# A change to a kernel

A Trainium2 kernel in Tile. Each change is traced through the code before it is run; then its result is given, and at the end why.

## The inputs

From the reference program:

~~~python
D_MODEL = 1024
BATCH = 1
SEQ = 1024
DEPTH = 2
DEC_BATCH = 1
DEC_SEQ = 32
PAST_LEN = 256
CHUNK = 64
N_MIXERS = 2
N_SGU_LAYERS = (DEPTH + 1) // 2
N_POOL_LAYERS = DEPTH // 2
D_SGU = 2 * D_MODEL
SGU_GROUPS = 8
SGU_GROUP_DIM = D_SGU // SGU_GROUPS
SGU_LEN = 128
POOL_WINDOWS = (2, 4, 8, 16)
POOL_GROUPS = len(POOL_WINDOWS)
POOL_GROUP_DIM = D_MODEL // POOL_GROUPS
POOL_MAX_W = max(POOL_WINDOWS)
POOL_STATE = POOL_MAX_W - 1
D_FF = 4 * D_MODEL
N_MOD = 6
EPS = 1e-6
kernel_name = "hybrid_sgu_pool_stream_encoder_step"
_drawn_inputs = setup_inputs
def setup_inputs(seed: int = 0) -> dict:
    key = jax.random.key(seed)
    ks = jax.random.split(key, 20)
    f32 = jnp.float32
    nrm = lambda k, shape, s=1.0: (jax.random.normal(k, shape, f32) * s)
    return {
        "x_prompt": nrm(ks[0], (BATCH, SEQ, D_MODEL)),
        "x_sample": nrm(ks[1], (DEC_BATCH, DEC_SEQ, D_MODEL)),
        "cache_pool": nrm(ks[2], (N_POOL_LAYERS, DEC_BATCH, POOL_STATE, D_MODEL)),
        "c_prompt": nrm(ks[3], (BATCH, D_MODEL)),
        "c_sample": nrm(ks[4], (DEC_BATCH, D_MODEL)),
        "g_norm": 1.0 + nrm(ks[5], (DEPTH, 4, D_MODEL), 0.05),
        "w_ada": nrm(ks[6], (DEPTH, D_MODEL, N_MOD * D_MODEL), 0.5 * D_MODEL ** -0.5),
        "b_ada": nrm(ks[7], (DEPTH, N_MOD * D_MODEL), 0.02),
        "sgu_w_in": nrm(ks[8], (N_SGU_LAYERS, D_MODEL, 2 * D_SGU), D_MODEL ** -0.5),
        "sgu_g_v": 1.0 + nrm(ks[9], (N_SGU_LAYERS, D_SGU), 0.05),
        "sgu_w_s": nrm(ks[10], (N_SGU_LAYERS, SGU_GROUPS, SGU_LEN, SGU_LEN), SGU_LEN ** -0.5),
        "sgu_b_s": 1.0 + nrm(ks[11], (N_SGU_LAYERS, SGU_GROUPS, SGU_LEN), 0.1),
        "sgu_w_out": nrm(ks[12], (N_SGU_LAYERS, D_SGU, D_MODEL), D_SGU ** -0.5),
        "pool_w_grp": nrm(ks[13], (N_POOL_LAYERS, POOL_GROUPS, POOL_GROUP_DIM, POOL_GROUP_DIM), POOL_GROUP_DIM ** -0.5),
        "pool_scale": 1.0 + nrm(ks[14], (N_POOL_LAYERS, D_MODEL), 0.1),
        "ffn_w_up": nrm(ks[15], (DEPTH, D_MODEL, D_FF), D_MODEL ** -0.5),
        "ffn_w_down": nrm(ks[16], (DEPTH, D_FF, D_MODEL), D_FF ** -0.5),
    }
def setup_inputs(seed=0):
    import zlib
    import numpy as np
    out = dict(_drawn_inputs(seed))
    spreads = {}
    factors = {}
    for name, (base, spread) in spreads.items():
        noise = np.random.default_rng([zlib.crc32(name.encode()), seed]).standard_normal(out[name].shape)
        drawn = base * np.exp(spread * noise) if base else spread * noise
        out[name] = __import__('jax').numpy.asarray(drawn.astype(out[name].dtype))
    for name, factor in factors.items():
        out[name] = (out[name] * factor).astype(out[name].dtype)
    return out
~~~

## The kernel

This version passes the check below. Parts that the changes do not touch are left out, as marked.

~~~python
from collections import deque
from contextlib import ExitStack
import concourse.bass as bass
import concourse.tile as tile
from concourse import mybir
from concourse.masks import make_identity
from concourse._compat import with_exitstack
F32 = mybir.dt.float32
F32R = mybir.dt.float32r
AF = mybir.ActivationFunctionType
ALU = mybir.AluOpType
AX = mybir.AxisListType
P = 128
D = 1024
KB = D // P
SEQ = 1024
DEC = 32
SGU = 2048
FF = 4096
# ... lines 20 to 26 stand in the diff
WINDOWS = (2, 4, 8, 16)
@with_exitstack
def tile_stream_encoder_step(
    ctx: ExitStack,
# ... lines 31 to 53 left out
):
    nc = tc.nc
    act = nc.scalar.activation
    mm = nc.tensor.matmul
    time = {"pe": 0.0, "dve": 0.0}
    def tick(us):
        time["pe"] += us
        time["dve"] = max(time["dve"], time["pe"] - 4.0)
# ... lines 62 to 69 left out
    tt = on_dve(nc.vector.tensor_tensor, 0.16, 930.0)
    stt = on_dve(nc.vector.scalar_tensor_tensor, 0.16, 840.0)
    ts = on_dve(nc.vector.tensor_scalar, 0.1, 930.0)
    def pool(name, **kw):
        return ctx.enter_context(tc.tile_pool(name=name, bufs=1, reuse_waits="tile", **kw))
    const = pool("const")
    work = pool("work")
    psum = pool("psum", space=bass.MemoryType.PSUM)
    dram = pool("dram", space=bass.MemoryType.DRAM)
    ncol = [p + s for _, p, s in TILES]
    segs = [
        [(0, p, 0)] + ([(p, s, 1)] if s else []) for _, p, s in TILES
# ... lines 82 to 96 stand in the diff
    pick = const.tile([P, 36], F32, name="pick")
    nc.vector.memset(pick, 0.0)
    nc.vector.memset(pick[:, 3:4], 1.0)
    inv = const.tile([P, 16], F32, name="inv")
    epsT = const.tile([P, 1], F32, name="eps")
    nc.vector.memset(epsT, EPS * D / P)
    for i in range(16):
# ... lines 104 to 112 stand in the diff
        return psum.tile([P, 512], F32, tag="pd", bufs=3, name=name)
# ... lines 114 to 122 stand in the diff
        return work.tile(shape, F32, tag="x3", bufs=3, name=name)
    def t_raw(name):
        return work.tile([P, 1024], F32, tag="raw", bufs=RAW_SLOTS, name=name)
    rows = [
# ... lines 127 to 135 left out
    vec_rows = [t_m(f"row{i}") for i in range(3)]
    vecs = [
        const.tile([P, sum(k for _, k in parts)], F32, name=f"vec{i}")
        for i, parts in enumerate(rows)
    ]
    def load_vectors(i, part):
# ... lines 142 to 149 left out
    def turn_conditions():
# ... lines 151 to 154 left out
        pt = ps_ms("csilT")
# ... lines 156 to 158 left out
    def turn_vectors():
        for raw, v in zip(vec_rows, vecs):
            n = v.shape[1]
            pt = ps_ms("rowT")
# ... lines 163 to 170 left out
    ssx = const.tile([P, 9], F32, name="ssx")
# ... lines 172 to 223 left out
        gs, _ = mixes[n]
# ... lines 225 to 242 left out
        l, c, _ = passes[n]
# ... lines 244 to 258 left out
    every = list(range(NT))
# ... lines 260 to 265 left out
    passes += [(1, c, [NT - 1]) for c in (6, 7)]
    rest = []
    def some_ada(n):
        for _ in range(min(n, len(rest))):
            add, l, j = rest.pop(0)
            add(l, j)
    for b in range(3):
        add_x(b)
    for q in range(4):
        for j in (8 + 2 * q, 9 + 2 * q, 2 * q, 2 * q + 1):
# ... lines 276 to 285 stand in the diff
    some_ada(8)
    for p in range(2, 4):
        w_vpiece(p)
        some_ada(8)
# ... lines 290 to 296 left out
    for n, (l, c, tiles) in enumerate(passes):
# ... lines 298 to 300 left out
        elif len(tiles) > 1:
# ... lines 302 to 304 left out
    wpos = {k: i for i, k in enumerate(worder)}
    wdone = set()
    raws = {}
    loads = {}
    state = {"issued": 0, "next": 0, "raw": 0, "used": 0, "folds": 0}
    deferred = []
# ... lines 311 to 323 stand in the diff
            kind, key, ap, shape = stream[k]
            if in_raw(k):
                if state["raw"] == RAW_SLOTS:
                    return
                state["raw"] += 1
                r = t_raw(f"raw{k}")
            elif kind == "x":
                r = x_rows[key // 3][:, key % 3] if key < 8 else junk[:, :, P : 2 * P]
            else:
                r = work.tile([P, 1024], F32, tag="W", bufs=W_SLOTS, name=f"raw{k}")
            if kind == "x":
                nr = P if key < 8 else DEC
                i = (nc.scalar if key == 2 else nc.sync).dma_start(
                    r[:nr], ap.rearrange("t (k n) -> t k n", n=P)
# ... lines 338 to 343 left out
    def do_w(key, r):
        wh = work.tile([P, 1024], F32R, tag="W", bufs=W_SLOTS, name="wh_" + "_".join(map(str, key)))
        wl = work.tile([P, 1024], F32R, tag="W", bufs=W_SLOTS, name="wl_" + "_".join(map(str, key)))
# ... lines 347 to 354 left out
    def ada_finish(l, sl, view):
# ... lines 356 to 358 left out
        tt(out=m, in0=view, in1=b.unsqueeze(3).broadcast_to([P, nk // 2, 2, NV]), op=ALU.add)
        which, k0 = sl // 4, 2 * (sl % 4)
        slot = {1: (0, 0), 2: (1, 1), 4: (2, 2), 5: (3, 3)}.get(which)
        if slot is not None:
            cf, gi = slot
# ... lines 364 to 404 left out
    def do_ada(l, sl, q, r, w):
        nq = w // 128
        if q == 0:
            aas = [
                work.tile([P, 512], F32, tag="aa", bufs=2, name=f"aa{l}_{sl}_{w}_{i}")
# ... lines 410 to 461 left out
    def defer(step, us=None):
        at = 0.0 if us is None else max(time["pe"], time["dve"]) + us
        deferred.append((at, step))
    def run_deferred(force=False):
        n = len(deferred)
        while n > 0 and (force or deferred[0][0] <= time["pe"]):
            deferred.pop(0)[1]()
            n -= 1
    def x_squares(b, r):
        nr = P if b < 8 else DEC
        act(
# ... lines 473 to 483 stand in the diff
            for i in range(4):
                k = half * 4 + i
# ... lines 486 to 492 stand in the diff
            else:
                act(out=dst, in_=src, func=AF.Copy)
    x_turns = deque()
    def do_x(b, r):
# ... lines 497 to 499 left out
        else:
            x_turns.append(lambda: x_turn(b, r))
# ... lines 502 to 509 left out
    def stream_step():
        k = state["next"]
        kind, key, ap, shape = stream[k]
# ... lines 513 to 533 left out
    def stream_waits():
        kind, key = stream[state["next"]][:2]
# ... lines 536 to 539 left out
        return kind in ("ada", "wide") and time["dve"] > time["pe"] + 0.5
# ... lines 541 to 558 left out
    def pull(force=False):
# ... lines 560 to 570 left out
        try:
            step = next(f[1])
# ... lines 573 to 593 left out
    def spread(t, ss, tag, out, dg):
        npr, nsm = TILES[t][1], TILES[t][2]
        blk = [(c * P, P) for c in range(npr // P)] + ([(npr, nsm)] if nsm else [])
        nb = len(blk)
        ms, r0, q = t_st(f"ms_{tag}"), t_st(f"r0_{tag}"), t_st(f"q_{tag}")
        ts(ms[:, :nb], ss[:, :nb], 1.0 / D, EPS, op0=ALU.mult, op1=ALU.add)
        act(out=r0[:, :nb], in_=ms[:, :nb], func=AF.Sqrt)
        nc.vector.reciprocal(out=r0[:, :nb], in_=r0[:, :nb])
        tt(out=q[:, :nb], in0=r0[:, :nb], in1=r0[:, :nb], op=ALU.mult)
        stt(out=q[:, :nb], in0=q[:, :nb], scalar=-0.5, in1=ms[:, :nb], op0=ALU.mult, op1=ALU.mult)
        stt(out=r0[:, :nb], in0=q[:, :nb], scalar=1.5, in1=r0[:, :nb], op0=ALU.add, op1=ALU.mult)
        yield False
        pb = ps_ms(f"pb_{tag}")
        for b, (c0, w) in enumerate(blk):
            act(out=dg[:w, c0 : c0 + w], in_=ident[:w, :w], func=AF.Copy, scale=r0[:w, b : b + 1])
        for b, (c0, w) in enumerate(blk):
            mm(pb[:, c0 : c0 + w], ones[:w, :], dg[:w, c0 : c0 + w], start=True, stop=True)
        out.append(pb)
        yield False
    class Stat:
        def __init__(self, t, tag, split=True):
# ... lines 615 to 621 stand in the diff
                out=sq[:, k, :] if w == 1 else sq[:, k : k + 2, :],
                in_=A(self.t, k) if w == 1 else src,
                func=AF.Square,
            )
            if w == 1:
                for j in [k - 1] if k < 7 else [6, 7] if self.split else [6]:
                    if j == 1 and not self.split:
                        stt(
                            out=sq[:, 0, :],
                            in0=sq[:, 0, :],
                            scalar=epsT,
                            in1=sq[:, j, :],
                            op0=ALU.add,
                            op1=ALU.add,
                        )
                    elif j > 0:
                        tt(out=sq[:, 0, :], in0=sq[:, 0, :], in1=sq[:, j, :], op=ALU.add)
            else:
                for j in [k - 2] if k < 6 else [4, 6]:
                    if j > 0:
                        tt(out=sq[:, 0:2, :], in0=sq[:, 0:2, :], in1=sq[:, j : j + 2, :], op=ALU.add)
                if k == 6:
# ... lines 644 to 650 stand in the diff
                stt(
                    out=b,
                    in0=sq[:, 0, :],
                    scalar=epsT,
                    in1=a.bitcast(F32),
                    op0=ALU.add,
                    op1=ALU.subtract,
                )
        def finish(self, out):
            n = self.n
            yield 1.2
            pn = ps_ms(f"pn_{self.tag}")
            for i, x in enumerate(self.parts):
# ... lines 664 to 670 stand in the diff
            stt(out=q, in0=pn[:, :n], scalar=-0.5 / D, in1=q, op0=ALU.mult, op1=ALU.mult)
            stt(out=r, in0=q, scalar=1.5, in1=r, op0=ALU.add, op1=ALU.mult)
            out.append(r)
            yield False
    def residual(st, l, cf, tag, out, store=True, stat=True):
        t = st.t
        n = ncol[t]
        xos = {}
        def load(k2):
            xos[k2] = t_x(f"xo_{tag}_{k2}", [P, 2, n])
            nc.sync.dma_start(xos[k2], xd[t][:, 2 * k2 : 2 * k2 + 2, :])
        got = []
        yield from st.finish(got)
        r = got[0]
        st2 = Stat(t, tag + "x")
        for half in range(2):
            for k2 in (2 * half, 2 * half + 1):
                load(k2)
            for k2 in (2 * half, 2 * half + 1):
                for k in (2 * k2, 2 * k2 + 1):
                    for c0, w, v in segs[t]:
                        a = A(t, k, c0, w)
                        stt(
                            out=a,
                            in0=a,
                            scalar=coef[:, l, cf, v, k : k + 1],
                            in1=r[:, c0 : c0 + w],
                            op0=ALU.mult,
# ... lines 699 to 711 stand in the diff
        got = []
# ... lines 713 to 720 stand in the diff
        for part in parts:
            xs = []
            for k, c0, w, v in part:
                x = A(t, k, c0, w)
                a = t_m(f"mt{t}_{k}_{v}")[:, :w] if keep else x
                stt(
                    out=a,
                    in0=x,
                    scalar=coef[:, l, cf, v, k : k + 1],
                    in1=r[:, c0 : c0 + w],
                    op0=ALU.mult,
                    op1=ALU.mult,
                )
                xs.append(a)
            for a, (k, c0, w, v) in zip(xs, part):
                b = mod[:, l, sh * 8 + k, v : v + 1]
                act(out=hh[t][:, k, c0 : c0 + w], in_=a, func=AF.Identity, bias=b, scale=1.0)
            for a, (k, c0, w, v) in zip(xs, part):
                stt(
                    out=hl[t][:, k, c0 : c0 + w],
                    in0=a,
                    scalar=mod[:, l, sh * 8 + k, v : v + 1],
                    in1=hh[t][:, k, c0 : c0 + w].bitcast(F32),
                    op0=ALU.add,
                    op1=ALU.subtract,
                )
# ... lines 747 to 766 stand in the diff
        if b < 8:
            t, c0, m = min(b // 3, 2), (b - 3 * min(b // 3, 2)) * P, P
        else:
            t, c0, m = 2, 256, DEC
        for k in ks:
            wh, wl = need_w(("v", p, k // 2))
            o = (k % 2) * 512
            if b == 8:
                a = hs[k // 4][:, k % 4, :]
                tick(0.46)
                mm(ps[: 2 * m, :], a, wh[:, o : o + 512], start=k == 0, stop=False)
                mm(ps[: 2 * m, :], a, wl[:, o : o + 512], start=False, stop=k == KB - 1)
# ... lines 779 to 781 left out
            tick(0.69)
            a_h = hh[t][:, k, c0 : c0 + m]
            a_l = hl[t][:, k, c0 : c0 + m]
            mm(ps[:m, :], a_h, wh[:, o : o + 512], start=k == 0, stop=False)
# ... lines 786 to 801 left out
    def stream_to(kind, key):
        k = max(i for i, s in enumerate(stream) if s[0] == kind and s[1] == key)
        while state["next"] <= k:
            stream_step()
        run_deferred()
    early_ps = [(ps_dn if b < 3 else ps_up)(f"pv0_{b}") for b in range(5)]
    h0, h1, h2 = (first_norm(t) for t in range(NT))
    def early_mm(bs, q):
        wh, wl = witem[("v", 0, q)]
        for second in (False, True):
            for b in bs:
                t, c0 = b // 3, b % 3 * P
                tick(0.46 if second else 0.92)
                for k in range(2):
                    kb = 2 * q + k
# ... lines 817 to 833 left out
    with tc.manual_schedule():
        load_vectors(2, slice(0, 2))
        issue()
        load_vectors(2, slice(2, 4))
        load_vectors(0, slice(0, 1))
        load_vectors(1, slice(0, 1))
        turn_conditions()
        stream_to("x", 1)
        turn_vectors()
        stream_to("x", 2)
# ... lines 844 to 846 left out
        stream_to("w", ("v", 0, 0))
        pe_folds.pop(0)()
        for q in range(4):
            next(h0)
            if q == 0:
# ... lines 852 to 862 stand in the diff
            if q < 3:
                conditions(q + 1)
                stream_to("w", ("v", 0, q + 1))
                early_mm((3,), q)
                pe_folds.pop(0)()
                early_mm((4,), q)
                if q == 2:
# ... lines 870 to 876 stand in the diff
        ps = ps_ms("pv0_5")
        v_mm(ps, 0, 5, range(KB))
        next(h2)
        early_end((0,))
        stream_to("w", ("v", 1, 1))
        early_end((1, 2))
        stream_to("w", ("v", 1, 2))
        early_end((3,))
        stream_to("w", ("v", 1, 3))
        early_end((4,))
        statistics(h2)
        v_end(ps, 0, 5)
        for _ in h2:
# ... lines 890 to 901 stand in the diff
    def v_rms(t):
        c = slice(3 * t, 3 * t + 3)
        x, m, q = rv[:, c], rms[:, c, 0], rms[:, c, 1]
        nc.vector.tensor_reduce(out=x, in_=ssqv[:, c, :], op=ALU.add, axis=AX.X)
        ts(m, x, 1.0 / SGU, EPS, op0=ALU.mult, op1=ALU.add)
        act(out=x, in_=m, func=AF.Sqrt)
        nc.vector.reciprocal(out=x, in_=x)
        tt(out=q, in0=x, in1=x, op=ALU.mult)
        stt(out=q, in0=q, scalar=-0.5, in1=m, op0=ALU.mult, op1=ALU.mult)
        stt(out=x, in0=q, scalar=1.5, in1=x, op0=ALU.add, op1=ALU.mult)
    v_order = [(1, b) for b in range(6)] + [(p, b) for p in range(2) for b in range(6, 9)]
    v_order += [(p, b) for p in range(2, 4) for b in range(9)]
    time["dve"] = time["pe"] + 8.0
    for p, b in v_order:
        ps = ps_dn(f"pv{p}_{b}")
        v_mm(ps, p, b, range(KB))
# ... lines 918 to 924 stand in the diff
    def sgu_state():
        for q in range(4):
            vs = t_x(f"vst{q}", [P, 512])
            nc.sync.dma_start(vs[:DEC, :], vd[SEQ : SEQ + DEC, q * 512 : (q + 1) * 512])
            gb = t_x(f"gvb{q}", [P, 512])
            nc.sync.dma_start(
                gb[:DEC, :], sgu_g_v[0, q * 512 : (q + 1) * 512].partition_broadcast(DEC)
            )
            stt(
                out=vs[:DEC, :],
                in0=vs[:DEC, :],
                scalar=rv[:DEC, 8:9],
                in1=gb[:DEC, :],
                op0=ALU.mult,
                op1=ALU.mult,
            )
            nc.sync.dma_start(state_sgu_sample[0, 0, :, q * 512 : (q + 1) * 512], vs[:DEC, :])
            yield False
    fillers.append(("state", sgu_state()))
    fold_lag[0] = 0.3
    pending = []
# ... lines 946 to 966 stand in the diff
    sgu = sgu_stack.enter_context(tc.tile_pool(name="sgu", bufs=1, reuse_waits="tile"))
    def sgu_group(g):
        wt = sgu.tile([P, P], F32, tag="wt", bufs=2, name=f"wt{g}")
        nc.sync.dma_start(wt, sgu_w_s[0, g])
        bb = sgu.tile([P, P], F32, tag="bs", bufs=2, name=f"bs{g}")
        nc.scalar.dma_start(bb, sgu_b_s[0, g].partition_broadcast(P))
        def turn():
            pt = ps_ms(f"wsT{g}")
            nc.tensor.transpose(pt[:, :P], wt, ident)
            nc.vector.tensor_copy(wt, pt[:, :P])
            nc.vector.memset(wt[64:P, 0:64], 0.0)
        return wt, bb, [turn]
    def sgu_item(p, t, mix, after):
        gs, tiles = mixes[p]
        last = t == tiles[-1]
        n = ncol[t]
        col0, npr, nsm = TILES[t]
        nch = npr // P
        hid = []
        vls, wrs = {}, {}
        def inputs(g):
            vl = vls[g] = t_x(f"vl{g}_{t}", [P, 3, 256])
            nc.sync.dma_start(
                vl[:, :nch, :],
# ... lines 991 to 999 stand in the diff
                turn.pop()()
            wr = wrs[g] = t_m(f"wr{g}_{t}")
            for c in range(nch):
                b = col0 // P + c
                ts(wr[:, c * P : (c + 1) * P], wt, rv[:, b : b + 1], None, op0=ALU.mult)
            if nsm:
                ts(wr[:nsm, npr : npr + nsm], wt[:nsm, :nsm], rv[:nsm, 8:9], None, op0=ALU.mult)
        us = []
        def up(g, k):
# ... lines 1009 to 1021 stand in the diff
            sps = []
            tick(0.48 * nch + 0.2)
            for k in range(2):
                sp = ps_dn(f"psp{g}_{t}_{k}")
                sps.append(sp)
                for c in range(nch):
                    mm(
                        sp[:, c * P : (c + 1) * P],
                        vl[:, c, k * P : (k + 1) * P],
                        wr[:, c * P : (c + 1) * P],
                        start=True,
                        stop=True,
                    )
# ... lines 1035 to 1050 stand in the diff
                    op0=ALU.mult,
                    op1=ALU.add,
# ... lines 1053 to 1069 stand in the diff
                terms = []
# ... lines 1071 to 1078 stand in the diff
                if after is not None:
                    st.square(d)
                if last and d % 4 == 3:
                    for g in gs:
# ... lines 1083 to 1086 left out
        for j in range(4):
            up(gs[j // 2], j % 2)
# ... lines 1089 to 1093 left out
        pending.append(down)
    def ffn_item(p, t, after):
        l, c, tiles = passes[p]
        last = t == tiles[-1]
        n = ncol[t]
# ... lines 1099 to 1113 stand in the diff
                wh, wl = need_w(("dn", p, d // 2))
                terms = []
# ... lines 1116 to 1123 stand in the diff
                if after is not None:
                    st.square(d)
                    if l == 1 and t == NT - 1:
                        scale_last(d)
# ... lines 1128 to 1130 left out
                if last and d % 2 == 1:
# ... lines 1132 to 1135 left out
        for j in range(4):
            up(j)
# ... lines 1138 to 1140 left out
        pending.append(down)
# ... lines 1142 to 1150 left out
        for c0, w, v in segs[t]:
            a = A(t, d, c0, w)
            act(out=a, in_=a, func=AF.Copy, scale=coef[:, 1, 3, v, d : d + 1])
    def turn_last(d):
        half = d // 4
        for i, (c0, _, _) in enumerate(LAST):
# ... lines 1157 to 1162 left out
    def mix_to_ffn(st, l):
# ... lines 1164 to 1167 left out
        if l == 1 and t == NT - 1:
            yield 0.5
            for i, (c0, r0, nr) in enumerate(LAST):
                for half in range(2):
                    pt = ps_ms(f"xt{i}_{half}")
                    tick(0.5)
                    for k in range(4):
                        nc.tensor.transpose(
                            pt[:, k * P : (k + 1) * P], A(t, 4 * half + k, c0, P), ident
                        )
                    xt = t_x(f"xt{i}_{half}", [P, 512])
                    act(out=xt[r0 : r0 + nr, :], in_=pt[r0 : r0 + nr, :], func=AF.Copy)
                    d = slice(half * 512, half * 512 + 512)
                    nc.sync.dma_start(xtd[r0 : r0 + nr, i, d], xt[r0 : r0 + nr, :])
                    yield False
        need_ada(l, 4)
        yield from modulate(out[0], l, 2, 3)
    def to_ffn0(st):
        fillers.append((f"ffn0_{st.t}", mix_to_ffn(st, 0)))
    for p, (gs, tiles) in enumerate(mixes):
        mix = {g: sgu_group(g) for g in gs}
        for t in tiles:
# ... lines 1190 to 1195 stand in the diff
        n = ncol[t]
        npr, nsm = TILES[t][1], TILES[t][2]
        def run():
            need_ada(0, 5)
            out = []
            yield from residual(st, 0, 3, f"r2_0_{t}", out)
            need_ada(1, 1)
            got = []
            yield from out[0].finish(got)
# ... lines 1205 to 1211 stand in the diff
                    pt = ps_ms(f"cacheT{half}")
                    for i in range(4):
                        k = half * 4 + i
                        nc.tensor.transpose(
                            pt[:, i * 16 : i * 16 + 15], cr[:15, i * P : (i + 1) * P], ident[:15, :15]
                        )
                    nc.vector.tensor_copy(
                        pool_ext["e"][:, half * 4 : half * 4 + 4, 1:16],
                        pt[:, :64].rearrange("p (a b) -> p a b", a=4)[:, :, 0:15],
                    )
                nc.vector.memset(pool_ext["e"][:, :, 0:1], 0.0)
                yield False
            for k in range(KB):
                for c0, w, v in segs[t]:
                    a = A(t, k, c0, w)
                    stt(
# ... lines 1228 to 1231 left out
                        op0=ALU.mult,
                        op1=ALU.mult,
                    )
                    dst = a if v == 0 else pool_ext["e"][:, k, 16 : 16 + w]
                    act(
                        out=dst,
                        in_=a,
                        func=AF.Identity,
                        bias=mod[:, 1, k, v : v + 1],
# ... lines 1241 to 1290 stand in the diff
                        tt(
                            out=cur[:, :, HALO : HALO + win],
                            in0=cur[:, :, HALO : HALO + win],
                            in1=inv[:, 0:win].unsqueeze(1).broadcast_to([P, 2, win]),
                            op=ALU.mult,
                        )
                        tt(
                            out=dst[:, :, 0:win],
                            in0=cur[:, :, HALO : HALO + win],
                            in1=hsrc[:, :, 0:win],
                            op=ALU.subtract,
                        )
                    o = win if first else 0
                    stt(
                        out=dst[:, :, o:],
                        in0=body[:, :, o:],
                        scalar=1.0 / win,
                        in1=hsrc[:, :, o:],
# ... lines 1309 to 1312 left out
            sp = Stat(t, f"rp_{t}")
# ... lines 1314 to 1344 left out
    def to_out(st):
        t = st.t
        col0, npr, nsm = TILES[t]
# ... lines 1348 to 1352 left out
        def last():
            turn_last(KB - 2)
            pn = ps_dn("pn_last")
            nb = len(LAST)
# ... lines 1357 to 1390 left out
        def run():
# ... lines 1392 to 1397 left out
            for c0, w, dst in blocks:
                tick(1.0)
                yo = t_raw(f"yo{t}_{c0}")
                for half in range(2):
                    pt = ps_ms(f"yT{t}_{c0}_{half}")
# ... lines 1403 to 1424 left out
def kernel(**inputs):
# ... lines 1426 to 1434 left out
    for name in _INS:
        a = _np.ascontiguousarray(inputs[name])
        arrays[f"in_{name}_dram"] = a
        args.append(
            nc.dram_tensor(
# ... lines 1440 to 1442 left out
    for i, (shape, dtype) in enumerate(_OUTS):
        dt = _mybir.dt.from_np(_np.dtype(dtype))
        args.append(nc.dram_tensor(f"out_{i}_dram", shape, dt, kind="ExternalOutput").ap())
# ... lines 1446 to 1449 left out
~~~

## The check

Each version is built for the chip and then run in the instruction-level simulator with its race detector on. The run must end, and the outputs must be finite and agree with the reference within bounds. A version can fail by a data race, a semaphore race, a deadlock, NaN or inf, wrong values, a read of memory that it has not written, or a refusal by the build. The simulator fills memory that was never written with NaN and refuses most reads of bytes that still belong to an earlier tile. Tile gives a tile its slot at its first write; tiles of one tag take their slots in the order in which the code first writes them, while other ready work may be reordered; a deadlock over slots is found when the kernel is built.

## Change 1, to the kernel above

~~~diff
--- before.py
+++ after.py
@@ -20,7 +20,9 @@
 EPS = 1e-6
 HALO = 16
 NV = 2
-TILES = [(0, 384, 0), (384, 384, 0), (768, 256, DEC)]
+TILES = [(0, 384, 0), (384, 384, DEC), (768, 256, 0)]
+WIDE = 384 + DEC
+X_ORDER = (0, 1, 2, 3, 4, 5, 8, 6, 7)
 NT = len(TILES)
 W_SLOTS = 16
 RAW_SLOTS = 3
@@ -82,15 +84,16 @@
     ]
     hh = [None] * NT
     hl = [None] * NT
-    acc = [const.tile([P, KB, HALO + n], F32, name=f"acc{t}") for t, n in enumerate(ncol)]
+    both = [None]
+    acc = [const.tile([P, KB, n], F32, name=f"acc{t}") for t, n in enumerate(ncol)]
     xd = [dram.tile([P, KB, n], F32, name=f"xd{t}") for t, n in enumerate(ncol)]
     vd = dram.tile([SEQ + DEC, SGU], F32, name="vd")
-    LAST = [(0, 0, P), (P, 0, P), (ncol[-1] - P, P - DEC, DEC)]
+    LAST = [(0, 0, P), (P, 0, P)]
     xtd = dram.tile([P, len(LAST), D], F32, name="xtd")
     ident = const.tile([P, P], F32, name="ident")
     make_identity(nc, ident)
     onesr = const.tile([P, P], F32R, name="ones")
-    one = work.tile([P, 384], F32, tag="c", bufs=3, name="one")
+    one = work.tile([P, WIDE], F32, tag="c", bufs=2, name="one")
     nc.vector.memset(one[:, :P], 1.0)
     nc.vector.tensor_copy(onesr, one[:, :P])
     ones = onesr.bitcast(F32)
@@ -104,9 +107,14 @@
         nc.vector.memset(inv[:, i : i + 1], 1.0 / (i + 1))
     def A(t, kb, c0=0, w=None):
         w = ncol[t] - c0 if w is None else w
-        return acc[t][:, kb, HALO + c0 : HALO + c0 + w]
+        return acc[t][:, kb, c0 : c0 + w]
     def room(part, t, name, dtype=F32):
         return work.tile([P, KB, ncol[t]], dtype, tag=f"h{part}{t}", bufs=1, name=name)
+    def double_room(name, dtype=F32):
+        return work.tile([P, KB, 2, ncol[-1]], dtype, tag="hd", bufs=1, name=name)
+    def halves(x):
+        y = x.rearrange("p k h n -> p (k h n)").rearrange("p (h m) -> p h m", h=2)
+        return y[:, 0], y[:, 1]
     def ps_up(name):
         return psum.tile([P, 512], F32, tag="pu", bufs=2, name=name)
     def ps_dn(name):
@@ -114,9 +122,9 @@
     def ps_ms(name):
         return psum.tile([P, 512], F32, tag="pm", bufs=3, name=name)
     def t_m(name):
-        return work.tile([P, 384], F32, tag="m", bufs=3, name=name)
+        return work.tile([P, WIDE], F32, tag="m", bufs=3, name=name)
     def t_c(name):
-        return work.tile([P, 384], F32, tag="c", bufs=3, name=name)
+        return work.tile([P, WIDE], F32, tag="c", bufs=2, name=name)
     def t_st(name):
         return work.tile([P, 4], F32, tag="st", bufs=6, name=name)
     def t_x(name, shape):
@@ -276,10 +284,10 @@
             add_ada(0, j)
         add_w(*v_item(0, q))
         if q == 0:
-            for b in range(3, 6):
+            for b in (3, 4, 5, 8):
                 add_x(b)
     first_ada = len(stream)
-    for b in range(6, 9):
+    for b in (6, 7):
         add_x(b)
     w_vpiece(1)
     rest += [(add_ada, 0, j) for j in range(16, 40)] + [(add_wide, 0, j) for j in range(40, 48)]
@@ -311,13 +319,13 @@
     def in_raw(k):
         kind, key = stream[k][:2]
         return kind != "x" and not (kind == "ada" and k < first_ada)
+    last_rows, junk = halves(double_room("x_last"))
+    junk = junk.rearrange("p (k n) -> p k n", k=KB)
     x_rows = [
-        room("h", t, f"x_rows{t}")
-        .rearrange("p k n -> p (k n)")[:, : ncol[t] // P * D]
-        .rearrange("p (b k n) -> p b k n", k=KB, n=P)
-        for t in range(NT)
+        room("h", t, f"x_rows{t}").rearrange("p k n -> p (k n)")[:, : ncol[t] // P * D]
+        for t in range(NT - 1)
     ]
-    junk = room("l", NT - 1, "xsq")
+    x_rows = [x.rearrange("p (b k n) -> p b k n", k=KB, n=P) for x in (*x_rows, last_rows)]
     def issue():
         while state["issued"] < len(stream):
             k = state["issued"]
@@ -473,11 +481,10 @@
             out=junk[:nr, :, :P],
             in_=r[:nr],
             func=AF.Square,
-            accum_out=ssx[:nr, b : b + 1],
+            accum_out=ssx[:nr, X_ORDER.index(b) : X_ORDER.index(b) + 1],
         )
     def x_turn(b, r):
-        t = min(b // 3, 2)
-        c0 = (b - 3 * t) * P
+        t, c0 = (b // 3, b % 3 * P) if b < 8 else (1, 384)
         nr = P if b < 8 else DEC
         for half in range(2):
             pt = ps_ms(f"xT{b}_{half}")
@@ -486,7 +493,7 @@
                 nc.tensor.transpose(
                     pt[:, i * nr : (i + 1) * nr], r[:nr, k, :], ident[:nr, :nr]
                 )
-            dst = acc[t][:, half * 4 : half * 4 + 4, HALO + c0 : HALO + c0 + nr]
+            dst = acc[t][:, half * 4 : half * 4 + 4, c0 : c0 + nr]
             src = pt[:, : 4 * nr].rearrange("p (a b) -> p a b", a=4)
             if half == 0 or t == 0:
                 nc.vector.tensor_copy(dst, src)
@@ -615,7 +622,11 @@
             self.t, self.tag, self.n, self.split = t, tag, ncol[t], split
         def square(self, k, src=None):
             if k == 0:
-                self.sq = room("l", self.t, f"sq_{self.tag}")
+                if self.t < NT - 1:
+                    self.sq = room("l", self.t, f"sq_{self.tag}")
+                else:
+                    x = halves(double_room(f"sq_{self.tag}"))[1]
+                    self.sq = x.rearrange("p (k n) -> p k n", k=KB)
             sq = self.sq
             w = 1 if src is None else 2
             act(
@@ -644,7 +655,8 @@
                     tt(out=sq[:, 0, :], in0=sq[:, 0, :], in1=sq[:, 1, :], op=ALU.add)
             if k + w == KB and self.split:
                 self.parts = [
-                    work.tile([P, 384], F32R, tag=g, bufs=3, name=f"s{g}_{self.tag}") for g in "cm"
+                    work.tile([P, WIDE], F32R, tag=g, bufs=b, name=f"s{g}_{self.tag}")
+                    for g, b in (("c", 2), ("m", 3))
                 ]
                 a, b = (x[:, : self.n] for x in self.parts)
                 act(out=a, in_=sq[:, 0, :], func=AF.Identity, bias=epsT)
@@ -664,7 +676,7 @@
                 mm(pn[:, :n], onesr, x[:, :n], start=i == 0, stop=i == 1)
             tick(0.4)
             q = t_m(f"q_{self.tag}")[:, :n]
-            r = work.tile([P, 384], F32, tag="rr", bufs=2, name=f"r_{self.tag}")[:, :n]
+            r = work.tile([P, WIDE], F32, tag="rr", bufs=2, name=f"r_{self.tag}")[:, :n]
             act(out=r, in_=pn[:, :n], func=AF.Abs_reciprocal_sqrt, scale=1.0 / D)
             act(out=q, in_=r, func=AF.Square)
             yield 2.5
@@ -699,13 +711,13 @@
                             op1=ALU.mult,
                         )
                     yield True
-                a = acc[t][:, 2 * k2 : 2 * k2 + 2, HALO:]
+                a = acc[t][:, 2 * k2 : 2 * k2 + 2, :]
                 tt(out=a, in0=a, in1=xos[k2], op=ALU.add)
                 if stat:
                     st2.square(2 * k2, a)
                 yield k2 % 2 == 0
         if store:
-            nc.sync.dma_start(xd[t], acc[t][:, :, HALO:])
+            nc.sync.dma_start(xd[t], acc[t])
         out.append(st2)
     def modulate(st, l, cf, sh, keep=False):
         t = st.t
@@ -713,8 +725,12 @@
         yield from st.finish(got)
         yield from apply(t, l, cf, sh, got[0])
     def apply(t, l, cf, sh, r, keep=False):
-        hh[t] = room("h", t, f"hh{l}_{cf}_{t}", F32R)
-        hl[t] = room("l", t, f"hl{l}_{cf}_{t}", F32R)
+        if t < NT - 1:
+            hh[t] = room("h", t, f"hh{l}_{cf}_{t}", F32R)
+            hl[t] = room("l", t, f"hl{l}_{cf}_{t}", F32R)
+        else:
+            both[0] = double_room(f"hd{l}_{cf}", F32R)
+            hh[t], hl[t] = both[0][:, :, 0, :], both[0][:, :, 1, :]
         parts = [[(k, *seg) for seg in segs[t]] for k in range(KB)]
         if keep and len(segs[t]) == 1:
             parts = [parts[k] + parts[k + 1] for k in range(0, KB, 2)]
@@ -747,20 +763,36 @@
             yield False
     def first_norm(t):
         n = ncol[t]
-        nb = 3
+        b0, nb = ((0, 3), (3, 4), (7, 2))[t]
         cp = t_c(f"r_h0_{t}")
         got = []
-        yield from spread(t, ssx[:, 3 * t : 3 * t + nb], f"h0_{t}", got, cp)
+        yield from spread(t, ssx[:, b0 : b0 + nb], f"h0_{t}", got, cp)
         act(out=cp[:, :n], in_=got[0][:, :n], func=AF.Copy)
         yield "statistics"
         yield from apply(t, 0, 0, 0, cp, keep=True)
-    def products(ps, n, terms):
+    def products(t, ps, terms):
+        n = ncol[t]
         last = len(terms) - 1
-        tick(3 * len(terms) * (0.004 + n / 2265.0))
+        tick(len(terms) * ((3 if t < NT - 1 else 2) * 0.004 + 3 * n / 2265.0))
         for i, (wh, wl, rh, rl) in enumerate(terms):
-            mm(ps[:, :n], wh, rh, start=i == 0, stop=False)
-            mm(ps[:, :n], wh, rl, start=False, stop=False)
-            mm(ps[:, :n], wl, rh, start=False, stop=i == last)
+            if t < NT - 1:
+                mm(ps[:, :n], wh, rh, start=i == 0, stop=False)
+                mm(ps[:, :n], wh, rl, start=False, stop=False)
+                mm(ps[:, :n], wl, rh, start=False, stop=i == last)
+            elif i < last:
+                mm(ps, wh, rl, start=i == 0, stop=False)
+                mm(ps[:, :n], wl, rh, start=False, stop=False)
+            else:
+                mm(ps[:, :n], wl, rh, start=False, stop=False)
+                mm(ps, wh, rl, start=False, stop=True)
+    def gather(t, ps, out, func):
+        n = ncol[t]
+        if t == NT - 1:
+            act(out=out, in_=ps[:, n : 2 * n], func=AF.Copy)
+            tt(out=out, in0=out, in1=ps[:, :n], op=ALU.add)
+            act(out=out, in_=out, func=func)
+        else:
+            act(out=out, in_=ps[:, :n], func=func)
     ssqv = const.tile([P, 9, 4], F32, name="ssqv")
     nc.vector.memset(ssqv, 1.0)
     def v_mm(ps, p, b, ks):
@@ -852,11 +884,12 @@
                 late_lo.pop()()
             early_mm((0, 1, 2), q)
             if q == 0:
-                stream_to("x", 5)
+                stream_to("x", 8)
                 next(h1)
                 x_turns.popleft()()
                 x_turns.popleft()()
                 next(h1)
+                x_turns.popleft()()
                 x_turns.popleft()()
                 statistics(h1)
             next(h1)
@@ -870,7 +903,7 @@
                     stream_to("x", 6)
             else:
                 early_mm((3, 4), q)
-        stream_to("x", 8)
+        stream_to("x", 7)
         while x_turns:
             x_turns.popleft()()
         next(h2)
@@ -890,12 +923,12 @@
             pass
     hs = []
     for half in range(2):
-        x = work.tile([P, 384], F32R, tag="rr", bufs=2, name=f"hs{half}")[:, : 8 * DEC].rearrange(
+        x = work.tile([P, WIDE], F32R, tag="rr", bufs=2, name=f"hs{half}")[:, : 8 * DEC].rearrange(
             "p (k n) -> p k n", k=4
         )
         ks = slice(4 * half, 4 * half + 4)
-        nc.vector.tensor_copy(x[:, :, 0:DEC], hh[NT - 1][:, ks, 256 : 256 + DEC])
-        nc.vector.tensor_copy(x[:, :, DEC:], hl[NT - 1][:, ks, 256 : 256 + DEC])
+        nc.vector.tensor_copy(x[:, :, 0:DEC], hh[1][:, ks, 384 : 384 + DEC])
+        nc.vector.tensor_copy(x[:, :, DEC:], hl[1][:, ks, 384 : 384 + DEC])
         hs.append(x)
     rv = const.tile([P, 9], F32, name="rv")
     rms = const.tile([P, 9, 2], F32, name="rms")
@@ -918,7 +951,7 @@
         v_end(ps, p, b)
         if p == 2 and b < NT:
             with tc.issue_after(loads[("v", 2, 3)]):
-                nc.sync.dma_start(xd[b], acc[b][:, :, HALO:])
+                nc.sync.dma_start(xd[b], acc[b])
         if p == 3 and b % 3 == 2:
             v_rms(b // 3)
         weave()
@@ -946,21 +979,27 @@
     def flush():
         while pending:
             pending.pop(0)()
-    def t_hid(kind, name):
-        return work.tile([P, 384], F32R, tag="h" + kind, bufs=5, name=name)
-    def split(dst_hi, dst_lo, src, n):
-        act(out=dst_hi[:, :n], in_=src[:, :n], func=AF.Copy)
-        tt(out=dst_lo[:, :n], in0=src[:, :n], in1=dst_hi[:, :n].bitcast(F32), op=ALU.subtract)
+    def split(t, src, name):
+        n = ncol[t]
+        x = work.tile([P, 2 * WIDE], F32R, tag="hid", bufs=5, name=name)
+        step = n if t == NT - 1 else WIDE
+        hi, lo = x[:, :n], x[:, step : step + n]
+        act(out=hi, in_=src[:, :n], func=AF.Copy)
+        tt(out=lo, in0=src[:, :n], in1=hi.bitcast(F32), op=ALU.subtract)
+        return hi, lo if t < NT - 1 else x[:, : 2 * n]
     def accumulate(t, d, ps, first):
         n = ncol[t]
+        parts = [ps[:, :n], ps[:, n : 2 * n]] if t == NT - 1 else [ps[:, :n]]
         if first:
-            act(out=A(t, d), in_=ps[:, :n], func=AF.Copy)
-        else:
-            tt(out=A(t, d), in0=A(t, d), in1=ps[:, :n], op=ALU.add)
+            act(out=A(t, d), in_=parts.pop(), func=AF.Copy)
+        for x in parts:
+            tt(out=A(t, d), in0=A(t, d), in1=x, op=ALU.add)
     def up_terms(wkey, t):
         wh, wl = need_w(wkey)
+        def low(k):
+            return hl[t][:, k, :] if t < NT - 1 else both[0][:, k].rearrange("p h n -> p (h n)")
         return [
-            (wh[:, k * P : (k + 1) * P], wl[:, k * P : (k + 1) * P], hh[t][:, k, :], hl[t][:, k, :])
+            (wh[:, k * P : (k + 1) * P], wl[:, k * P : (k + 1) * P], hh[t][:, k, :], low(k))
             for k in range(KB)
         ]
     sgu_stack = ExitStack()
@@ -991,9 +1030,8 @@
                 vd[col0 : col0 + npr, g * 256 : (g + 1) * 256].rearrange("(c p) d -> p c d", p=P),
             )
             if nsm:
-                nc.sync.dma_start(
-                    vl[:nsm, nch, :], vd[SEQ : SEQ + nsm, g * 256 : (g + 1) * 256]
-                )
+                vl_s = vls[g, "s"] = t_c(f"vls{g}_{t}")
+                nc.sync.dma_start(vl_s[:nsm, :256], vd[SEQ : SEQ + nsm, g * 256 : (g + 1) * 256])
         def factors(g):
             wt, _, turn = mix[g]
             while turn:
@@ -1009,13 +1047,13 @@
             if k == 0:
                 inputs(g)
             ps = ps_up(f"pu{g}_{t}_{k}")
-            products(ps, n, up_terms(("u", p, g, k), t))
+            products(t, ps, up_terms(("u", p, g, k), t))
             if k == 0:
                 factors(g)
             if last:
                 w_finish(("u", p, g, k))
             u = t_m(f"u{g}_{t}_{k}")
-            act(out=u[:, :n], in_=ps[:, :n], func=AF.Gelu_apprx_tanh)
+            gather(t, ps, u[:, :n], AF.Gelu_apprx_tanh)
             us.append(u)
         def gate(g):
             vl, wr, bb = vls[g], wrs[g], mix[g][1]
@@ -1035,16 +1073,16 @@
                 if nsm:
                     mm(
                         sp[:, npr : npr + nsm],
-                        vl[:nsm, nch, k * P : (k + 1) * P],
+                        vls[g, "s"][:nsm, k * P : (k + 1) * P],
                         wr[:nsm, npr : npr + nsm],
                         start=True,
                         stop=True,
                     )
             for k, sp in enumerate(sps):
                 f = 2 * g + k
-                s = t_c(f"s{g}_{t}_{k}")
+                u = us.pop(0)[:, :n]
                 stt(
-                    out=s[:, :npr].rearrange("p (c j) -> p c j", j=P),
+                    out=sp[:, :npr].rearrange("p (c j) -> p c j", j=P),
                     in0=sp[:, :npr].rearrange("p (c j) -> p c j", j=P),
                     scalar=gvT[:, f : f + 1],
                     in1=bb.unsqueeze(1).broadcast_to([P, nch, P]),
@@ -1053,17 +1091,15 @@
                 )
                 if nsm:
                     stt(
-                        out=s[:, npr : npr + nsm],
+                        out=sp[:, npr : npr + nsm],
                         in0=sp[:, npr : npr + nsm],
                         scalar=gvT[:, f : f + 1],
                         in1=bb[:, :nsm],
                         op0=ALU.mult,
                         op1=ALU.add,
                     )
-                tt(out=s[:, :n], in0=s[:, :n], in1=us.pop(0)[:, :n], op=ALU.mult)
-                a, b = t_hid("h", f"ush{g}_{t}_{k}"), t_hid("l", f"usl{g}_{t}_{k}")
-                split(a, b, s, n)
-                hid.append((a, b))
+                tt(out=u, in0=sp[:, :n], in1=u, op=ALU.mult)
+                hid.append(split(t, u, f"us{g}_{t}_{k}"))
         def down():
             for d in range(KB):
                 ps = ps_dn(f"po{gs[0]}_{t}_{d}")
@@ -1071,8 +1107,8 @@
                 for j, (a, b) in enumerate(hid):
                     wh, wl = need_w(("o", p, gs[j // 2], d // 4))
                     o = (j % 2) * 512 + (d % 4) * P
-                    terms.append((wh[:, o : o + P], wl[:, o : o + P], a[:, :n], b[:, :n]))
-                products(ps, n, terms)
+                    terms.append((wh[:, o : o + P], wl[:, o : o + P], a, b))
+                products(t, ps, terms)
                 accumulate(t, d, ps, gs[0] == 0)
                 if d == 0 and after is not None:
                     st = Stat(t, f"rs_{t}")
@@ -1099,15 +1135,13 @@
         hid = []
         def up(j):
             ps = ps_up(f"pf{l}_{c}_{t}_{j}")
-            products(ps, n, up_terms(("up", p, j), t))
+            products(t, ps, up_terms(("up", p, j), t))
             if last:
                 w_finish(("up", p, j))
             r = t_m(f"r{l}_{c}_{t}_{j}")
-            act(out=r[:, :n], in_=ps[:, :n], func=AF.Relu)
-            a, b = t_hid("h", f"fh{l}_{c}_{t}_{j}"), t_hid("l", f"fl{l}_{c}_{t}_{j}")
+            gather(t, ps, r[:, :n], AF.Relu)
             act(out=r[:, :n], in_=r[:, :n], func=AF.Square)
-            split(a, b, r, n)
-            hid.append((a, b))
+            hid.append(split(t, r, f"f{l}_{c}_{t}_{j}"))
         def down():
             for d in range(KB):
                 ps = ps_dn(f"pg{l}_{c}_{t}_{d}")
@@ -1116,8 +1150,8 @@
                 for j in range(4):
                     o = j * 256 + (d % 2) * P
                     a, b = hid[j]
-                    terms.append((wh[:, o : o + P], wl[:, o : o + P], a[:, :n], b[:, :n]))
-                products(ps, n, terms)
+                    terms.append((wh[:, o : o + P], wl[:, o : o + P], a, b))
+                products(t, ps, terms)
                 accumulate(t, d, ps, c == 0)
                 if d == 0 and after is not None:
                     st = Stat(t, f"rf{l}_{t}", l == 0 or t < NT - 1)
@@ -1190,6 +1224,8 @@
             sgu_item(p, t, mix, to_ffn0 if gs[-1] == 7 else None)
     sgu_stack.close()
     late = pool("late")
+    halo = late.tile([P, KB, HALO], F32, name="halo")
+    nc.vector.memset(halo, 0.0)
     pool_ext = {}
     def to_pool(st):
         t = st.t
@@ -1205,7 +1241,7 @@
             r = got[0]
             if nsm:
                 ext = t_m("ext")
-                pool_ext["e"] = ext.rearrange("p (k c) -> p k c", k=KB)
+                pool_ext["e"] = ext[:, : KB * 48].rearrange("p (k c) -> p k c", k=KB)
                 for half in range(2):
                     cr = t_x(f"cache{half}", [P, 512])
                     nc.sync.dma_start(cr[:15, :], cache_pool[0, 0, :, half * 512 : (half + 1) * 512])
@@ -1241,50 +1277,71 @@
                         scale=1.0,
                     )
                 yield False
-            if t == 0:
-                nc.vector.memset(acc[0][:, :, 0:HALO], 0.0)
-            if t + 1 < NT:
-                nc.vector.tensor_copy(acc[t + 1][:, :, 0:HALO], acc[t][:, :, n : n + HALO])
-            yield 0.5 if t == NT - 1 else False
-            if t == NT - 1:
-                for src, out_ap, nm in (
-                    (acc[t][:, :, HALO + npr - 16 : HALO + npr], state_pool_prompt[0, 0], "p"),
-                    (pool_ext["e"][:, :, 32:48], state_pool_sample[0, 0], "s"),
-                ):
-                    for half in range(2):
-                        so = t_x(f"stp_{nm}{half}", [P, 512])
-                        pt = ps_ms(f"stT_{nm}{half}")
-                        tick(0.5)
-                        for i in range(4):
-                            nc.tensor.transpose(
-                                pt[:16, i * P : (i + 1) * P], src[:, half * 4 + i, :], ident
-                            )
-                        nc.vector.tensor_copy(so[:16, :], pt[:16, :])
-                        nc.sync.dma_start(out_ap[:, half * 512 : (half + 1) * 512], so[1:16, :])
-                    yield False
-            parts = [(acc[t][:, :, 0 : HALO + npr], npr, 0, "p")]
+            yield 0.5 if nsm or t == NT - 1 else False
+            if nsm or t == NT - 1:
+                if nsm:
+                    src, out_ap, nm = pool_ext["e"][:, :, 32:48], state_pool_sample[0, 0], "s"
+                else:
+                    src, out_ap, nm = acc[t][:, :, npr - 16 : npr], state_pool_prompt[0, 0], "p"
+                for half in range(2):
+                    so = t_x(f"stp_{nm}{half}", [P, 512])
+                    pt = ps_ms(f"stT_{nm}{half}")
+                    tick(0.5)
+                    for i in range(4):
+                        nc.tensor.transpose(
+                            pt[:16, i * P : (i + 1) * P], src[:, half * 4 + i, :], ident
+                        )
+                    nc.vector.tensor_copy(so[:16, :], pt[:16, :])
+                    nc.sync.dma_start(out_ap[:, half * 512 : (half + 1) * 512], so[1:16, :])
+                yield False
+            parts = [(acc[t][:, :, 0:npr], halo, npr, 0, "p")]
             if nsm:
-                parts.append((pool_ext["e"], nsm, npr, "s"))
-            for src, w, dst0, nm in parts:
+                e = pool_ext["e"]
+                parts.append((e[:, :, HALO:], e[:, :, 0:HALO], nsm, npr, "s"))
+            for src, before, w, dst0, nm in parts:
                 for g in range(4):
-                    cur = src[:, 2 * g : 2 * g + 2, :]
+                    g2 = slice(2 * g, 2 * g + 2)
+                    hsrc, b = src[:, g2, :], before[:, g2, :]
+                    cur = None
                     lo = 0
                     step = 1
                     for lev in range(g + 1):
                         nxt = t_x(f"win{t}{nm}{g}_{lev}", [P, 2, HALO + w])
                         lo += step
-                        tt(
-                            out=nxt[:, :, lo:],
-                            in0=cur[:, :, lo:],
-                            in1=cur[:, :, lo - step : HALO + w - step],
-                            op=ALU.add,
-                        )
+                        if lev == 0:
+                            tt(
+                                out=nxt[:, :, HALO + 1 :],
+                                in0=hsrc[:, :, 1:],
+                                in1=hsrc[:, :, : w - 1],
+                                op=ALU.add,
+                            )
+                            tt(
+                                out=nxt[:, :, HALO : HALO + 1],
+                                in0=hsrc[:, :, 0:1],
+                                in1=b[:, :, HALO - 1 :],
+                                op=ALU.add,
+                            )
+                            if g > 0:
+                                tt(
+                                    out=nxt[:, :, 1:HALO],
+                                    in0=b[:, :, 1:],
+                                    in1=b[:, :, : HALO - 1],
+                                    op=ALU.add,
+                                )
+                            if nm == "p" and t < NT - 1:
+                                nc.vector.tensor_copy(b, hsrc[:, :, w - HALO :])
+                        else:
+                            tt(
+                                out=nxt[:, :, lo:],
+                                in0=cur[:, :, lo:],
+                                in1=cur[:, :, lo - step : HALO + w - step],
+                                op=ALU.add,
+                            )
                         cur = nxt
                         step *= 2
                         yield True
                     body = cur[:, :, HALO:]
-                    hsrc = src[:, 2 * g : 2 * g + 2, HALO:]
-                    dst = acc[t][:, 2 * g : 2 * g + 2, HALO + dst0 : HALO + dst0 + w]
+                    dst = acc[t][:, g2, dst0 : dst0 + w]
                     win = WINDOWS[g]
                     first = t == 0
                     if first:
~~~

### Trace

1. Hunks in order.
- TILES: the 32 decode columns move from tile 2 to tile 1, so ncol = 384, 416, 256. WIDE = 416, and X_ORDER is new.
- `acc` loses its HALO columns. LAST has two entries. Tag "c" goes from 3 to 2 slots of 416.
- `double_room`, `halves`: tag "hd", one slot [P, 8, 2, 256].
- Stream order: x block 8 now comes with 3, 4, 5.
- `x_rows`, `junk`, the `ssx` columns and `x_turn` are re-indexed.
- Stat: `sq` of tile 2 lives in "hd"; its parts use the wider tiles.
- `residual`, `apply`, `first_norm`: new views, `both[0]`, and statistics slices (0,3), (3,4), (7,2).
- `products`, `gather`, `accumulate`: tile 2 uses a 512-column moving operand into a full bank.
- Head schedule: `stream_to("x", 8)`, one more `x_turns.popleft()()`, then `stream_to("x", 7)`.
- `hs` reads tile 1. `split` and tag "hid" replace the pair of tags.
- SGU: `vls` in tag "c"; the gate works in PSUM.
- Pool: a separate `halo` tile, and the sample part runs with tile 1.

2. Does `junk` still fit? `double_room` has 4096 elements; each half has 2048. `last_rows` holds two blocks of 1024, for keys 6 and 7. `junk` is [P, 8, 256]: squares go to columns 0:128 and block 8 lands in `junk[:, :, P : 2 * P]`, columns 128:256. These are disjoint and in bounds. x_rows1 uses 3072 of 8*416 = 3328 elements.

3. Do the statistics columns match? X_ORDER puts block 8 at index 6, and 6 and 7 at indices 7 and 8. `((0, 3), (3, 4), (7, 2))[t]` reads 3,4,5,8 for tile 1 and 6,7 for tile 2. `spread` builds blk for tile 1 as three of 128 plus (384, 32), nb = 4, and `t_st` has 4 columns. They agree.

4. `products` on tile 2: `mm(ps, wh, rl)` has rl = [hi | lo], 512 columns, exactly one 2 KiB bank. The first such matmul has start=True over the whole bank; with 8 or 4 terms i = 0 is never last. Columns 0:256 collect wh·hi and wl·hi; 256:512 collect wh·lo. `gather` and `accumulate` add the two halves, with one PSUM operand per Vector instruction, as the Trainium skill's PSUM page requires. Sound.

5. Gate: `stt(out=sp..., in0=sp...)` is an fp32 Vector read and write of PSUM, with `bb` in SBUF. The same page allows a 4-byte Vector write. `tt(out=u, in0=sp[:, :n], in1=u)` has one PSUM input. Legal.

6. Pool halo: for each g, level 0 reads `b`, then `tensor_copy(b, hsrc[:, :, w - HALO :])` saves the raw tail before `dst` overwrites acc. Level 1 reads from cur[1], which level 0 wrote for g > 0. `nc.vector.memset(halo, 0.0)` covers tile 0. The sample part takes e[0:16] as its halo and e[16:48] as its body, w = 32. Right.

7. Now the head schedule against the generators. Who advances `h1`, and how far does one step go? In `apply`, `parts = [[(k, *seg) for seg in segs[t]] for k in range(KB)]` gives eight parts. The pairing is under `if keep and len(segs[t]) == 1:`, and it makes four parts of two k. The loop ends each part with `yield False`.

8. Before the change segs[1] had one segment, so one `next(h1)` wrote k = 2q and 2q+1. After it, segs[1] = [(0, 384, 0), (384, 32, 1)], length 2, so no pairing: each step writes one k.

9. Run the q loop.
- q = 0: `statistics(h1)` precedes the step; its body is left out, but by its name and the yield "statistics" it stops there. The unconditional `next(h1)` then writes k = 0 of hh[1] and hl[1].
- Then `early_mm((3,), q)` has t, c0 = 1, 0 and `kb = 2 * q + k` with k in 0, 1: kb = 0 and 1.
- Row k = 1 of hh[1] has not been written when these matmuls are traced.
- q = 1: the step writes k = 1; the matmuls need 2 and 3.
- q = 3: the step writes k = 3, and `early_mm((3, 4), q)` needs 6 and 7.

10. Could another printed line advance `h1`? In the q == 0 branch, two `next(h1)` come before `statistics(h1)` and serve the two yields of `spread`. Nothing after `next(h1)` touches h1: lines 863 to 869 are printed, and the code after the loop drives only h2. So k = 4 to 7 stay unwritten when `v_mm(ps, 0, 5, range(KB))` reads all eight rows of tile 1, and when `hs` copies `hh[1][:, ks, 384 : 384 + DEC]`. The body of `early_mm` is partly left out, but its kb and t are printed, and `v_mm` prints `hh[t][:, k, c0 : c0 + m]`.

11. What do the bytes hold? hh[1] sits in tag "h1", one slot, earlier used by x_rows1. Row 1 is elements 416 to 831, inside the 3072 written by block loads of the earlier tile. The read is thus of bytes that still hold another tile's data, which the simulator refuses. hl[1] in tag "l1" has no earlier printed writer, so its row 1 would be unwritten memory. Both are the same class.

12. Would ordering save it? A matmul traced before the write of its row can only be ordered ahead of that write; with `manual_schedule` around the head the traced order is the plan. And rows 4 to 7 have no printed writer at all.

13. Other places, briefly. Tag "c" with 2 slots: cp of h0 and h1 overlap and h2's comes after h0 finishes its four steps; `one` is dead by then. Because h1 never finishes, its last traced reader is k = 3, so this adds no block. Later, vls and Stat parts share two slots; each is released by its own matmul, which needs no later "c" tile in the printed lines. The hidden flush points leave this open.

14. Weighing: the new arithmetic and views hold up. The fault is the head's one step per q, which no longer covers two k rows of tile 1 once it has two segments. It occurs on every schedule and in the first projection matmuls. The forecast is a refused read of unwritten or stale bytes in hh[1] or hl[1].

Verdict before the run: it reads memory that it has not written, or goes out of bounds (chance of passing: 4 in 100).

### Result

The version read memory that it had not written, or went out of bounds.

~~~text
RuntimeError: Attempt to read data for sbuf tensor hh0_0_1_397 (id: 68) accessed memory that's potentially conflicting with
  - x_rows1_119 (line 112, id: 28)
~~~

## Trying a fix

Steps 7 to 12 found it: `hh0_0_1_397` (id 68) is hh[1], and `x_rows1_119` (line 112, id 28) is the tile whose bytes its unwritten rows still hold. The repair owes two `apply` steps per q; pairing in `parts` would need four "m" tiles against three slots.

~~~diff
--- before.py
+++ after.py
@@ -894,4 +894,5 @@
                 statistics(h1)
             next(h1)
+            next(h1)
             if q < 3:
                 conditions(q + 1)
~~~

Two steps per q write k = 2q and 2q + 1 of both segments before blocks 3 and 4 read them; four passes make exactly the eight yields of `apply`. Each step holds two "m" tiles, as a pair did before. The risk lies in later code that has not yet run, such as the sample part of the pool. That keeps the odds moderate. Chance of passing: 68 in 100.

The patched version passed the check.

The run confirms that two steps of `h1` per q give `early_mm`, `v_mm` and `hs` written rows, and that the sample part passes in the simulator; the patched version was not run on a chip. It cures the fault; the pairing inside tile 1's steps was lost by change 1 itself, and the patch does not bring it back. Four "m" tiles are needed only while `a = t_m(f"mt{t}_{k}_{v}")[:, :w]` takes one per segment.

## Why change 1 failed

The rule is that the two rows `kb = 2 * q + k` that `early_mm` reads in a pass of the q loop must be written before that read, in that pass or an earlier one. Before the change, `if keep and len(segs[t]) == 1:` met it with one `next(h1)`, because tile 1 had one segment; the two-segment tile 2 was safe because `for _ in h2` drove it to its end.

On a chip (not run) the matmuls would multiply stale x bytes, and rows 4 to 7 are never produced: real harm by the code.

The trace in hindsight. The forecast was right, by the true cause. Steps 8 and 9 decided it, and the recount agrees with them. Step 9 leaned on the left-out body of `statistics`, and steps 9 and 10 on the partly left-out `early_mm`; the message fits both for `hh`, but it does not name the reading instruction, so that the read was kb = 1 at q = 0 is likely, not shown. For `hl`, step 11 remains unshown by a run. Step 13 left open the two slots of tag "c"; a deadlock over slots is found when the kernel is built, and change 1 itself, with those lines, was built and reached the simulator, so that doubt was already closed there.

To carry over. When a change moves a segment from one tile to another, recheck each test on the segment count that fixes how much a generator writes per `next`, against the rows its consumer reads after that step. If the pairing is widened, count the temporary tiles that one step keeps alive against the slots of their tag.
